# A change to a kernel

A Trainium2 kernel in raw Bass. Each change is traced through the code before it is run; then its result is given, and at the end why.

## The inputs

From the reference program:

~~~python
D_MODEL = 1024
BATCH = 1
SEQ = 1024
DEPTH = 1
SB_HEADS = 8
SB_HEAD_DIM = 64
SB_WIDTH = SB_HEADS * SB_HEAD_DIM
MLA_HEADS = 4
MLA_NOPE_DIM = 128
MLA_ROPE_DIM = 64
MLA_QK_DIM = MLA_NOPE_DIM + MLA_ROPE_DIM
MLA_V_DIM = 128
MLA_Q_RANK = 384
MLA_KV_RANK = 256
MLA_WIDTH = MLA_HEADS * MLA_V_DIM
MIX_WIDTH = SB_WIDTH + MLA_WIDTH
IN_PROJ_WIDTH = 3 * SB_WIDTH + MLA_Q_RANK + MLA_KV_RANK + MLA_ROPE_DIM
D_FF = -(-8 * D_MODEL // (3 * 256)) * 256
N_MOD = 6
BLOCK_Q = 128
ROPE_THETA = 10000.0
EPS = 1e-6
kernel_name = "hymba_sb_mla_adaln_layer"
_drawn_inputs = setup_inputs
def setup_inputs(seed: int = 0) -> dict:
    key = jax.random.key(seed)
    ks = jax.random.split(key, 24)
    f32 = jnp.float32
    def w(k, shape, fan_in):
        return jax.random.normal(k, shape, f32) * (fan_in ** -0.5)
    def gain(k, n):
        return 1.0 + 0.01 * jax.random.normal(k, (DEPTH, n), f32)
    x = jax.random.normal(ks[0], (BATCH, SEQ, D_MODEL), f32)
    c = jax.random.normal(ks[1], (BATCH, D_MODEL), f32)
    offsets = jax.random.randint(ks[2], (BATCH, 1), 0, 512, dtype=jnp.int32)
    positions = offsets + jnp.arange(SEQ, dtype=jnp.int32)[None, :]
    return {
        "x": x,
        "c": c,
        "positions": positions,
        "w_ada": w(ks[3], (DEPTH, D_MODEL, N_MOD * D_MODEL), D_MODEL) * 0.5,
        "b_ada": 0.01 * jax.random.normal(ks[4], (DEPTH, N_MOD * D_MODEL), f32),
        "norm_attn": gain(ks[5], D_MODEL),
        "norm_ffn": gain(ks[6], D_MODEL),
        "w_in": w(ks[7], (DEPTH, D_MODEL, IN_PROJ_WIDTH), D_MODEL),
        "q_a_norm": gain(ks[8], MLA_Q_RANK),
        "w_q_up": w(ks[9], (DEPTH, MLA_Q_RANK, MLA_HEADS * MLA_QK_DIM), MLA_Q_RANK),
        "kv_a_norm": gain(ks[10], MLA_KV_RANK),
        "w_kv_up": w(ks[11], (DEPTH, MLA_KV_RANK, MLA_HEADS * (MLA_NOPE_DIM + MLA_V_DIM)), MLA_KV_RANK),
        "q_norm": gain(ks[12], MLA_QK_DIM),
        "k_nope_norm": gain(ks[13], MLA_NOPE_DIM),
        "k_rope_norm": gain(ks[14], MLA_ROPE_DIM),
        "out_norm_sb": gain(ks[15], SB_WIDTH),
        "out_norm_mla": gain(ks[16], MLA_WIDTH),
        "w_out": w(ks[17], (DEPTH, MIX_WIDTH, D_MODEL), MIX_WIDTH),
        "w_gate": w(ks[18], (DEPTH, D_MODEL, D_FF), D_MODEL),
        "w_up": w(ks[19], (DEPTH, D_MODEL, D_FF), D_MODEL),
        "w_down": w(ks[20], (DEPTH, D_FF, D_MODEL), D_FF),
    }
def setup_inputs(seed=0):
    import zlib
    import numpy as np
    out = dict(_drawn_inputs(seed))
    spreads = {}
    factors = {'b_ada': 3.931,
     'norm_attn': 8.0,
     'norm_ffn': 8.0,
     'q_a_norm': 8.0,
     'kv_a_norm': 8.0,
     'q_norm': 8.0,
     'k_nope_norm': 8.0,
     'k_rope_norm': 8.0,
     'out_norm_sb': 8.0,
     'out_norm_mla': 8.0}
    for name, (base, spread) in spreads.items():
        noise = np.random.default_rng([zlib.crc32(name.encode()), seed]).standard_normal(out[name].shape)
        drawn = base * np.exp(spread * noise) if base else spread * noise
        out[name] = __import__('jax').numpy.asarray(drawn.astype(out[name].dtype))
    for name, factor in factors.items():
        out[name] = (out[name] * factor).astype(out[name].dtype)
    return out
~~~

## The kernel

This version passes the check below. Parts that the changes do not touch are left out, as marked.

~~~python
import numpy as np
from contextlib import ExitStack
import concourse.bass as bass
from concourse import mybir
F32 = mybir.dt.float32
F32R = mybir.dt.float32r
BF16 = mybir.dt.bfloat16
I32 = mybir.dt.int32
ALU = mybir.AluOpType
ACT = mybir.ActivationFunctionType
AX = mybir.AxisListType
P = 128
S = 1024
D = 1024
NT = S // P
KD = D // P
SBH, SBD = 8, 64
MH, NOPE, ROPE, VD = 4, 128, 64, 128
# ... lines 19 to 23 left out
HALF = ROPE // 2
NEG = -1e30
PRIME = 2
C_C, C_B, C_GA, C_GF, C_QA, C_KVA, C_KN = 0, 8, 56, 64, 72, 75, 77
C_ON = 78
NCOL = 86
R_Q, R_KR, R_FREQ = 0, QK, QK + ROPE
NROW = R_FREQ + HALF
# ... lines 32 to 51 left out
class Chain:
    def __init__(self, eng, sem):
        self.eng, self.sem, self.base, self.n, self.at = eng, sem, 0, 0, 0
# ... lines 55 to 60 left out
    def begin(self, i, per):
        self.base, self.n = self.base + self.n, 0
        self.at = self.base + i * per
    def end(self, times, per):
        assert self.n == per, (self.n, per)
        self.base, self.n = self.base + times * per, 0
        self.at = self.base
ORDER0 = [7, 1, 5, 3, 2, 4, 0, 6]
ORDER1 = [1, 3, 0, 2, 4, 5, 6, 7]
UNITS = [(e, i) for e in range(2) for i in ORDER0]
NU = len(UNITS)
LAG = 3
NM, NS = MH // 2 * NU, SBH // 2 * NU
WARM = 40
BLOCKS = [NT - i for _, i in UNITS]
# ... lines 76 to 82 stand in the diff
HEAD_DMAS = 5
OUT_GROUP = 4
# ... lines 85 to 89 left out
def build(nc, xT, cols_d, rows_d, pos_d, ada1_d, ada2_d, win_d, qup_d, kvup_d, wout_d, gu_d, down_d, x2_d, t_d, out_d):
    ctx = ExitStack()
    base = 16512
    def at(name, shape, dt, kb):
        return nc.alloc_sbuf_tensor_at(name, shape, dt, offset=base + int(kb * 1024))
# ... lines 95 to 99 left out
    cols = at("cols", [P, NCOL], F32, 2.0)
# ... lines 101 to 103 left out
    trig = at("trig", [P, NT, 2, HALF], F32, 4.125)
# ... lines 105 to 134 left out
    lowT = at("lowT", [P, 6, S], F32, 82)
# ... lines 136 to 141 left out
    ang = at("ang", [P, NT, 2, HALF], F32, 190)
    turns = at("turns", [P, NT, 2, HALF], F32, 192)
# ... lines 144 to 147 left out
    UQH = at("UQH", [P, 3, MH * QK], F32R, 106)
    UQL = at("UQL", [P, 3, MH * QK], F32R, 115)
    UKH = at("UKH", [P, 2, D], F32R, 124)
    UKL = at("UKL", [P, 2, D], F32R, 132)
    LH = [at(f"LH{s}", [P, 5, P], F32R, 10 + 2.5 * s) for s in range(2)]
    LL = [at(f"LL{s}", [P, 5, P], F32R, 15 + 2.5 * s) for s in range(2)]
# ... lines 154 to 156 left out
    rope_c = at("rope_c", [P, 5, 2, HALF], F32, 31)
    rope_s = at("rope_s", [P, 5, 2, HALF], F32, 32.25)
    QN = at("QN", [P, MH, S], F32, 142)
    KN = at("KN", [P, MH, S], F32, 158)
    VM = at("VM", [P, NT, MH * VD], F32, 174)
    QRK = at("QRK", [P, 3, S], F32, 190)
# ... lines 163 to 170 stand in the diff
    mkL = [at(f"mkL{e}", [P, S], F32R, 118 + 16 * e) for e in range(2)]
    mrH = [at("mrH0", [P, S], F32R, 138), at("mrH1", [P, S], F32R, 142)]
    mrL = [at("mrL0", [P, S], F32R, 202), at("mrL1", [P, S], F32R, 158)]
    o_mla = at("o_mla", [P, NT, MH * VD], F32, 82)
    pairQH = at("pairQH", [P, S], F32R, 106)
# ... lines 176 to 183 stand in the diff
    left = [at(f"left{s}", [P, S + 8], F32, 158 + 4.5 * s) for s in range(2)]
    wT = [at(f"wT{s}", [P, S], F32, 167 + 4 * s) for s in range(2)]
# ... lines 186 to 223 left out
    ps = ctx.enter_context(nc.psum_tensor("ps", [P, 8, 512], F32))
    def pair(b, n=S):
        return ps[:, b:b + 2, :].rearrange("p b n -> p (b n)")[:, 0:n]
# ... lines 227 to 233 stand in the diff
        h2L_done h2f_done silu_done t_done x_s x_h x_l g_s g_h g_l g_mm g_s1 g_c g_silu g_t
        d_h d_l th_done tl_done d_tile d_mm xres_in y_done y_out""".split()
    sem = {n: ctx.enter_context(nc.semaphore(n)) for n in names}
# ... lines 237 to 242 left out
    head_in = [ctx.enter_context(nc.semaphore(f"head_in{e}")) for e in range(2)]
    raw_in = [ctx.enter_context(nc.semaphore(f"raw_in{k}")) for k in range(2)]
# ... lines 245 to 250 stand in the diff
        return o_sb[:, ORDER0.index(tt), :]
    def by_heads(ap):
# ... lines 253 to 263 left out
    def half(hf):
        return slice(512 * hf, 512 * hf + 512)
# ... lines 266 to 272 left out
    def repeat(eng, n, body):
        if n == 1:
            body(0)
        else:
            with eng.Fori(0, n) as i:
                body(i)
    @block.sync
    def _(sp):
# ... lines 281 to 285 left out
        sp.dma_start(cols[:], cols_d).then_inc(sem["small_in"], 16)
# ... lines 287 to 298 left out
        for t0, n in SEGMENTS:
            def body(i, t0=t0, step=step):
                for u in range(2):
                    load_raw(t0 + 2 + 2 * i + u, t0 + u, i, one(win_d[bass.ds(t0 + 2 + 2 * i + u, 1)].rearrange("o p n -> p o n")))
                sp.wait_ge(sem["ada_acc"], step + i + 1)
                sp.dma_start(ada2[:], one(ada2_d[bass.ds(step + i, 1)].rearrange("o p n -> p o n"))).then_inc(sem["ada2_in"], 16)
            repeat(sp, n, body)
# ... lines 306 to 310 left out
        for r in range(N_T + N_V, N_IN + N_UP):
            if r in UP_RAW:
                k = UP_RAW.index(r)
                load_raw(r, r, 0, qup_d[k] if k < 3 else kvup_d[k - 3])
            else:
                load_raw(r, r, 0, win_d[N_T + (WIN_RAW.index(r) - N_T) % N_V])
        def stack_head(p, e):
            own, other = slice(64 * e, 64 * e + 64), slice(64 - 64 * e, 128 - 64 * e)
            sp.wait_ge(sem["s_h"], 2 * p + 2)
            sp.wait_ge(sem["s_l"], 2 * p + 2)
            for dst, src in ((headQ[e][own, :], pairQH[own, :]), (headQ[e][other, :], pairQL[own, :]), (headKH[e][own, :], pairKH[own, :]),
                             (headKH[e][other, :], pairKH[own, :]), (headKL[e][own, :], pairKL[own, :])):
# ... lines 323 to 334 left out
        with sp.Fori(0, N_OUT // 2 - 1) as i:
            for u in range(2):
                r = raw_index(H_OUT) + 2 + u
                load_raw(r + 2 * i, r, i, one(wout_d[bass.ds(2 + u + 2 * i, 1)].rearrange("o p n -> p o n")))
# ... lines 339 to 351 left out
        def store_t(f):
            if f < N_STD:
                sp.wait_ge(sem["t_done"], f + 1 + PRIME)
# ... lines 355 to 391 left out
    def _(pool):
        for n in ("q_r", "rk_done"):
            pool.sem_inc(sem[n], PRIME)
# ... lines 395 to 425 left out
        def head_rsqrt(i):
            for u in range(2):
                tt = 2 * i + u
                pool.wait_ge(sem["q_ms"], tt + 1)
                nc.gpsimd.tensor_tensor(rstd[:, u, 0:4], qms[:, u, 0:4], nhalf[:, 0:4], ALU.pow).then_inc(sem["q_r"], 1)
# ... lines 431 to 438 stand in the diff
        for e, u in ((0, NU + 7), (1, 2 * NU - 1)):
            pool.wait_ge(sem["m_qk"], after(u))
# ... lines 441 to 443 left out
        for s in range(2):
            pool.memset(left[s][:, 0:1], 1.0).then_inc(sem["left_one"], 1)
        pool.wait_ge(sem["left_one"], 2)
        pool.wait_ge(sem["n_ms"], 1)
        nc.gpsimd.tensor_tensor(nrs[:], nms[:], nhalf[:, 0:NT], ALU.pow).then_inc(sem["n_r"], 1)
        for hf in range(2):
            pool.wait_ge(sem["o_ms"], hf + 1)
            t = slice(4 * hf, 4 * hf + 4)
# ... lines 452 to 468 left out
    def _(act):
        for n in ("in_evac", "lh_done", "q_sq", "k_sq", "kv_free", "k_scaled", "t_act", "m_exp", "m_ta", "s_nb", "s_b", "s_ta", "silu_done"):
            act.sem_inc(sem[n], PRIME)
        A = nc.scalar.activation
        def split(h, par, i):
# ... lines 474 to 476 left out
            A(WH[par % 2][:], raw[r % 2][:], ACT.Copy).then_inc(sem["split_h"], 1)
        act.wait_ge(sem["small_in"], 48)
        A(silu_c[:], cols[:, C_C:C_C + KD], ACT.Silu).then_inc(sem["silu_c_done"], 1)
        act.wait_ge(sem["silu_zero"], 1)
        A(silu_w[:, :, 0:1], cols[:, C_C:C_C + KD].unsqueeze(2), ACT.Silu).then_inc(sem["silu_c_done"], 1)
# ... lines 482 to 489 left out
        A(trig[:], ang[:], ACT.Sin).then_inc(sem["trig_done"], 1)
# ... lines 491 to 495 left out
        def in_tile(t, par, i, dst, last=False):
# ... lines 497 to 499 left out
            A(dst, pair(2 * (par % 2)), ACT.Copy).then_inc(sem["in_evac"], 1)
        def in_pair(t0, i):
            for u in range(2):
                t = t0 + 2 * i + u
                dst = one(lowT[:, bass.ds(t, 1), :]) if t0 < 6 else qkT[:, t - 6, :]
                in_tile(t, t0 + u, i, dst)
        split(2, 2, 0)
        in_tile(0, 0, 0, lowT[:, 0, :], last=True)
        in_tile(1, 1, 0, lowT[:, 1, :], last=True)
        repeat(act, 2, lambda i: in_pair(2, i))
        in_pair(6, 0)
        def low_square(k):
            if k >= 3:
                act.wait_ge(sem["low_add"], k - 2)
            A(sql[k if k < 3 else k - 2][:], lowT[:, k, :], ACT.Square).then_inc(sem["low_sq"], 1)
# ... lines 515 to 521 left out
        def value_out(tt):
            act.wait_ge(sem["v_mm"], tt - tt // 4 + 1)
            A(VS[:, tt, :], ps[:, tt % 4, :], ACT.Copy).then_inc(sem["v_even"], 1)
# ... lines 525 to 529 left out
        def up_split(k):
            r = UP_RAW[k]
            act.wait_ge(raw_in[r % 2], 16 * (r // 2 + 1))
            dst, src = (UQH[:, k, :], raw[r % 2][:, 0:MH * QK]) if k < 3 else (UKH[:, k - 3, :], raw[r % 2][:])
            A(dst, src, ACT.Copy).then_inc(sem["split_h"], 1)
# ... lines 535 to 539 left out
        up_split(3)
        up_split(4)
        value_out(4)
# ... lines 543 to 553 stand in the diff
            A(work[s][:, 0:MH * QK].rearrange("p (b n) -> p b n", b=2), ps[:, 0:2, 0:384], ACT.Square).then_inc(sem["q_sq"], 1)
            if not last:
                low_split(tt + 1, 1 - s)
            act.wait_ge(sem["kv_mm"], after(tt))
            act.wait_ge(sem["k_ms"], tt)
            kv = ps[:, 2:4, :].rearrange("p b (h c n) -> p (b h) c n", h=2, c=2)
            A(ksq[:, 0:512].rearrange("p (h n) -> p h n", h=MH), kv[:, :, 0, :], ACT.Square).then_inc(sem["k_sq"], 1)
# ... lines 561 to 567 stand in the diff
            act.wait_ge(sem["kv_free"], 3 * tt + 3 + PRIME)
            for h in range(MH):
                o = 768 if h == 0 else 896 + 128 * h
                A(work[s][:, o:o + P], work[s][:, o:o + P], ACT.Copy, scale=rstd[:, s, 4 + h:5 + h]).then_inc(sem["k_scaled"], 1)
        def one3(ap):
            return ap.rearrange("p o (h n) -> p (o h) n", h=MH)
# ... lines 574 to 585 stand in the diff
            dst, src = {"r": (mrH[p], QRK[:, p, t]), "q": (mqH[e], QN[:, 2 * p + e, t]), "k": (mkH[e], KN[:, 2 * p + e, t])}[what]
            A(dst[:, t], src, ACT.Copy).then_inc(sem["m_h"], 1)
        def first_split(t):
            for what in "rqk":
                mla_split(what, 0, 0, t)
        def next_split(what, p, e):
            if what == "stick q":
                stick_q(p)
            elif what == "stick k":
                stick_k(p)
            else:
                mla_split(what, p, e)
# ... lines 598 to 612 stand in the diff
            n = G0[v] * P
            A(pmT[v % 2][:, 0:n], ps[:, 4, 0:n], ACT.Copy).then_inc(sem["m_ta"], 1)
        def stick_copy(u):
# ... lines 616 to 619 left out
            A(wT[v % 2][:, 0:n], pair(4, n), ACT.Copy).then_inc(sem["s_ta"], 1)
        def stick_q(p):
# ... lines 622 to 625 left out
            A(pairQH[:], qkT[:, p, :], ACT.Copy).then_inc(sem["s_h"], 1)
        def stick_k(p):
            A(pairKH[:], qkT[:, 4 + p, :], ACT.Copy).then_inc(sem["s_h"], 1)
        def mla_squares(tt):
            A(junk[:], o_mla[:, tt, :], ACT.Square, accum_out=nss[:, tt:tt + 1]).then_inc(sem["n_sq"], 1)
        def mla_scale(tt):
            A(o_mla[:, tt, :], o_mla[:, tt, :], ACT.Copy, scale=nrs[:, tt:tt + 1]).then_inc(sem["n_scaled"], 1)
        def mla_high(g):
            hf, c = MLA_GROUPS[g]
            act.wait_ge(sem["n_mm"], g + 1)
            A(mixH[4 + c][:, half(hf)], ps[:, MLA_BANK[g], :], ACT.Copy, scale=cols[:, C_ON + 4 + c:C_ON + 5 + c]).then_inc(sem["n_h"], 1)
# ... lines 637 to 644 left out
        def stick_high(g):
            hf, c = STICK_GROUPS[g]
            act.wait_ge(sem["o_mm"], g + 1)
            A(mixH[c][:, half(hf)], ps[:, STICK_BANK[c], :], ACT.Copy, scale=cols[:, C_ON + c:C_ON + c + 1]).then_inc(sem["mix_h"], 1)
        def mla_step(u):
# ... lines 650 to 652 left out
            act.wait_ge(sem["m_tr"], after(u - 2))
            A(pm[v % 2][:, 0:n], pair(2 * (v % 2), n), ACT.Exp, bias=nmx[:, v:v + 1], scale=QK ** -0.5,
# ... lines 655 to 660 stand in the diff
            i, v = divmod(u, NU)
            last = i == SBH // 2 - 1
# ... lines 663 to 709 left out
        for tt in range(4):
            A(stick_heads(tt), stick_heads(tt), ACT.Copy, scale=ors[:, tt:tt + 1]).then_inc(sem["o_scaled"], 1)
# ... lines 712 to 715 left out
        def out_tile(t, par, i):
# ... lines 717 to 719 left out
            A(sq2[par % 2][:], one(x2[:, bass.ds(t, 1), :]), ACT.Square).then_inc(sem["x2_sq"], 1)
# ... lines 721 to 726 left out
        repeat(act, N_OUT // 2 - 2, out_pair)
# ... lines 728 to 752 left out
        def sum_high(k, dst, src):
            act.wait_ge(sem["x_s"], k + 1)
            A(dst, src[:], ACT.Copy).then_inc(sem["x_h"], 1)
# ... lines 756 to 762 left out
        def slot_high(u, q):
            if q in (Q_G1, Q_G2, Q_U2):
                act.wait_ge(sraw_in[u % 2], 16 * (u // 2 + 1))
            else:
                act.wait_ge(sem["g_s"], 4 * u + (Q_S1, Q_S3, Q_S2, Q_S4).index(q) + 1)
            A(slH[q][:], operand(u, q), ACT.Copy).then_inc(sem["g_h"], 1)
# ... lines 769 to 775 left out
        A(h2H[:, 0:4, 512:S], tB[:], ACT.Copy).then_inc(sem["x_h"], 1)
        for u in range(NSU):
            for q in range(NQ):
                act.wait_ge(sem["g_mm"], NQ * u + q + 1)
                if q == Q_G1:
                    if u:
                        act.wait_ge(sem["g_c"], 5 * (u - 1) + 1)
                    A(s1[:], ps[:, B_A, :], ACT.Copy).then_inc(sem["g_s1"], 1)
# ... lines 784 to 795 left out
        def down_split(d):
# ... lines 797 to 801 left out
            A(TH[d % 2][:], traw[d % 2][:], ACT.Copy).then_inc(sem["th_done"], 1)
            act.wait_ge(d_in[d % 2], 16 * (d // 2 + 1))
            A(dWH[d % 2][:], draw[d % 2][:], ACT.Copy).then_inc(sem["d_h"], 1)
# ... lines 805 to 807 left out
    def _(dve):
        for n in ("q_free", "kr_free", "work_done", "t_dve", "m_max", "m_nm", "m_tv", "m_o", "s_scan", "s_wd", "s_o", "t_done", "ll_done", "x2_done", "sqa_done"):
            dve.sem_inc(sem[n], PRIME)
        V = nc.vector
        ch = Chain(dve, sem["dve"])
# ... lines 813 to 841 left out
        def wsplit(h, par):
            r = raw_index(par)
            dve.wait_ge(sem["split_h"], h + (r - par) + 1)
            V.tensor_tensor(WL[par % 2][:], raw[r % 2][:], WH[par % 2][:], ALU.subtract).then_inc(sem["split_l"], 1)
# ... lines 846 to 858 left out
        V.tensor_scalar(ms[:, 0, :], rss[:], 1.0 / D, EPS, ALU.mult, ALU.add).then_inc(sem["stat_ms"], 1)
        wsplit(0, 0)
        dve.wait_ge(sem["stat_r"], 1)
        for hf in range(2):
            t = slice(4 * hf, 4 * hf + 4)
            V.tensor_tensor(diag1[:, t, :], ident[:].unsqueeze(1).broadcast_to([P, 4, P]), rms[:, 0, t].unsqueeze(2).broadcast_to([P, 4, P]), ALU.mult).then_inc(sem["stat_diag"], 1)
        wsplit(1, 1)
        def scale_shift(g):
# ... lines 867 to 871 left out
            V.scalar_tensor_tensor(a1[:, j], mod1[:, 8 + 2 * g:10 + 2 * g], 1.0, cols[:, C_GA + 2 * g:C_GA + 2 * g + 2], ALU.add, ALU.mult).then_inc(sem["a1_done"], 1)
        def normalize(j):
            V.tensor_tensor(x_in[:, j, :], x_in[:, j, :], pair(6), ALU.mult).then_inc(sem["xr_done"], 1)
        def h_low(j):
            dve.wait_ge(sem["hH_done"], j + 1)
            dve.wait_ge(sem["h_done"], j + 1)
            V.tensor_tensor(hL[:, j, :], x_in[:, j, :], hH[:, j, :], ALU.subtract).then_inc(sem["hL_done"], 1)
# ... lines 879 to 898 left out
        def ada_step(step):
            dve.wait_ge(sem["ada2_in"], 16 * (step + 1))
            dve.wait_ge(sem["ada_acc"], step + 1)
            V.scalar_tensor_tensor(acc2[:], ada2[:], silu_c[:, bass.ds(step, 1)], acc2[:], ALU.mult, ALU.add).then_inc(sem["ada_acc"], 1)
        wsplit(2, 2)
        ada_step(0)
        repeat(dve, 2, lambda i: in_pair(2, i, i + 1))
# ... lines 906 to 908 left out
        for k, (b, n) in enumerate(((6, QR), (4, KVR))):
            dve.wait_ge(sem["low_mm"], k + 1)
            ch(V.reduce_sum(lss[:, k, :], pair(b).rearrange("p (t n) -> p t n", t=NT), axis=AX.X))
            ch.sync()
            V.tensor_scalar(ms[:, 1 + k, :], lss[:, k, :], 1.0 / n, EPS, ALU.mult, ALU.add).then_inc(sem["stat_ms"], 1)
# ... lines 914 to 917 left out
        for k in range(5):
            g = 0 if k < 3 else 1
            dve.wait_ge(sem["stat_bc"], 3 + g)
            V.scalar_tensor_tensor(lowT[:, k, :], lowT[:, k, :], cols[:, C_QA + k:C_QA + k + 1], pair(4 + 2 * g), ALU.mult, ALU.mult).then_inc(sem["low_done"], 1)
# ... lines 922 to 925 left out
        def value_out(tt):
            if tt % 4 == 3:
                dve.wait_ge(sem["pe_tile"], after(N_T + tt))
            else:
                dve.wait_ge(sem["v_mm"], tt - tt // 4 + 1)
            V.tensor_copy(VS[:, tt, :], ps[:, tt % 4, :]).then_inc(sem["v_odd"], 1)
# ... lines 932 to 934 left out
        def up_split(k):
            r = UP_RAW[k]
            dve.wait_ge(sem["split_h"], r + 1)
            if k < 3:
                V.tensor_tensor(UQL[:, k, :], raw[r % 2][:, 0:MH * QK], UQH[:, k, :], ALU.subtract).then_inc(sem["split_l"], 1)
            else:
                V.tensor_tensor(UKL[:, k - 3, :], raw[r % 2][:], UKH[:, k - 3, :], ALU.subtract).then_inc(sem["split_l"], 1)
# ... lines 942 to 952 left out
        ch(V.tensor_tensor(mod2[:], mod2[:], cols[:, C_B + 16:C_B + 48], ALU.add))
        ch.sync()
        ch(V.scalar_tensor_tensor(a2[:], mod2[:, 16:24], 1.0, cols[:, C_GF:C_GF + KD], ALU.add, ALU.mult))
# ... lines 956 to 958 left out
        up_split(4)
        value_out(5)
# ... lines 961 to 970 stand in the diff
            ch(V.reduce_sum(ssq[:, s, 0:4], w[:, 0:MH * QK].rearrange("p (h n) -> p h n", h=MH), axis=AX.X))
            ch.sync()
            V.tensor_scalar(qms[:, s, 0:4], ssq[:, s, 0:4], 1.0 / QK, EPS, ALU.mult, ALU.add).then_inc(sem["q_ms"], 1)
            if not last:
                low_split(tt + 1, 1 - s)
            dve.wait_ge(sem["q_r"], after(tt))
            for h in range(MH):
                o = QK * (h % 2)
                V.scalar_tensor_tensor(w[:, QK * h:QK * (h + 1)], ps[:, h // 2, o:o + QK], rstd[:, s, h:h + 1], rows[:, R_Q:R_Q + QK],
                                       ALU.mult, ALU.mult).then_inc(sem["q_free"], 1)
            dve.wait_ge(sem["k_sq"], 2 * tt + 2 + PRIME)
            ch(V.reduce_sum(ssq[:, s, 4:8], ksq[:, 0:512].rearrange("p (h n) -> p h n", h=MH), axis=AX.X))
            ch(V.reduce_sum(ssq[:, s, 8:9], ksq[:, 512:576], axis=AX.X))
            ch.sync()
            V.tensor_scalar(qms[:, s, 4:8], ssq[:, s, 4:8], 1.0 / NOPE, EPS, ALU.mult, ALU.add)
            V.tensor_scalar(qms[:, s, 8:9], ssq[:, s, 8:9], 1.0 / ROPE, EPS, ALU.mult, ALU.add).then_inc(sem["k_ms"], 1)
            if not first:
                turn_out(tt - 1)
            dve.wait_ge(sem["rk_done"], after(tt))
            V.scalar_tensor_tensor(w[:, 896:960], ps[:, 7, 64:128], rstd[:, s, 8:9], rows[:, R_KR:R_KR + ROPE], ALU.mult, ALU.mult).then_inc(sem["kr_free"], 1)
            dve.wait_ge(sem["kr_free"], after(tt))
            dve.wait_ge(sem["q_free"], 4 * tt + 4 + PRIME)
# ... lines 993 to 999 stand in the diff
            ch(V.tensor_tensor(rot[s][:, 0:5, HALF:ROPE], rope_c[:, :, 1, :], rope_s[:, :, 0, :], ALU.add))
            ch.sync()
            V.tensor_copy(rot[s][:, 5, :], rot[s][:, 4, :]).then_inc(sem["work_done"], 1)
# ... lines 1003 to 1018 stand in the diff
            V.tensor_tensor(lo[:, t], x, hi[:, t], ALU.subtract).then_inc(sem["m_l"], 1)
        def first_split(k, t):
            for n, what in enumerate("rqk"):
                mla_split(what, 0, 0, k + n, t)
        def next_split(what, p, e):
            if what == "stick q":
                stick_q(p)
            elif what == "stick k":
# ... lines 1027 to 1040 stand in the diff
                dve.wait_ge(sem["m_av"], after(i * NU + v - 2))
                n0, n = G0[v] * P, BLOCKS[v] * P
                V.tensor_copy(pmT[v % 2][:, n0:n], ps[:, 5, 0:n - n0]).then_inc(sem["m_tv"], 1)
        def stick_q(p):
            dve.wait_ge(sem["s_h"], 2 * p + 1)
            V.tensor_tensor(pairQL[:], qkT[:, p, :], pairQH[:], ALU.subtract).then_inc(sem["s_l"], 1)
        def stick_k(p):
            dve.wait_ge(sem["s_h"], 2 * p + 2)
            V.tensor_tensor(pairKL[:], qkT[:, 4 + p, :], pairKH[:], ALU.subtract).then_inc(sem["s_l"], 1)
        def maxima(done, recips):
            return min(done, NM) + recips + PRIME
        def mla_finish(u):
# ... lines 1053 to 1057 left out
            V.tensor_scalar(o_mla[:, qt, (2 * p + e) * VD:(2 * p + e + 1) * VD], ps[:, 6 + k % 2, 0:VD], rden[:, k:k + 1], None, ALU.mult).then_inc(sem["m_o"], 1)
        def mla_step(u):
# ... lines 1060 to 1063 left out
            dve.wait_ge(sem["m_max"], maxima(u + 1, max(0, u - 3)))
            V.tensor_scalar(nmx[:, v:v + 1], mx[:, v:v + 1], -(QK ** -0.5), None, ALU.mult).then_inc(sem["m_nm"], 1)
            if u >= 2:
# ... lines 1067 to 1072 stand in the diff
            i, k = divmod(u, NU)
            bank, c = stick_out(i, k)
            if last_head(i, k):
                dve.wait_ge(sem["s_av"], after(u))
                V.tensor_copy(stick_heads(ORDER1[k - NT])[:, (SBH - 1) * SBD:], ps[:, bank, 0:SBD]).then_inc(sem["s_o"], 1)
            elif k % OUT_GROUP == OUT_GROUP - 1:
# ... lines 1079 to 1082 left out
        def stick_step(u):
# ... lines 1084 to 1088 left out
            V.tensor_tensor_scan(left[v % 2][:, 1:n], omb[v % 2][:, 0:n - 1], omb[v % 2][:, 0:n - 1], 1.0, ALU.mult, ALU.bypass).then_inc(sem["s_scan"], 1)
            if u < 2:
                mla_copy(MH // 2 - 1, NU - 2 + u)
            dve.wait_ge(sem["s_b"], after(u))
            dve.wait_ge(sem["s_scan"], after(u))
            V.tensor_tensor(beta[v % 2][:, 0:n], beta[v % 2][:, 0:n], left[v % 2][:, 0:n], ALU.mult).then_inc(sem["s_wd"], 1)
# ... lines 1095 to 1104 left out
            if i == SBH // 2 - 2 and v == NT + 2:
                dve.wait_ge(sem["n_sq"], NT)
                V.tensor_scalar(nms[:], nss[:], 1.0 / 512, EPS, ALU.mult, ALU.add).then_inc(sem["n_ms"], 1)
            if last and v >= NU - 2:
                mla_low(v - NU + 2)
        def mla_low(g):
            hf, c = MLA_GROUPS[g]
            dve.wait_ge(sem["n_h"], g + 1)
            V.scalar_tensor_tensor(mixL[4 + c][:, half(hf)], ps[:, MLA_BANK[g], :], cols[:, C_ON + 4 + c:C_ON + 5 + c], mixH[4 + c][:, half(hf)],
                                   ALU.mult, ALU.subtract).then_inc(sem["n_l"], 1)
        def stick_mean_squares(hf):
            dve.wait_ge(sem["o_sq"], 4 * hf + 4)
            t = slice(4 * hf, 4 * hf + 4)
            V.tensor_scalar(oms[:, t], oss[:, t], 1.0 / 512, EPS, ALU.mult, ALU.add).then_inc(sem["o_ms"], 1)
        def stick_low(g):
            hf, c = STICK_GROUPS[g]
            dve.wait_ge(sem["mix_h"], g + 1)
            V.scalar_tensor_tensor(mixL[c][:, half(hf)], ps[:, STICK_BANK[c], :], cols[:, C_ON + c:C_ON + c + 1], mixH[c][:, half(hf)],
                                   ALU.mult, ALU.subtract).then_inc(sem["mix_l"], 1)
        for u in range(NM):
            mla_step(u)
        dve.wait_ge(sem["left_one"], 2)
# ... lines 1127 to 1140 left out
        for tt in range(4, NT):
            V.tensor_scalar(stick_heads(tt), stick_heads(tt), ors[:, tt:tt + 1], None, ALU.mult).then_inc(sem["o_scaled"], 1)
# ... lines 1143 to 1146 left out
        def out_tile(t, par, b):
# ... lines 1148 to 1150 left out
            xt = one(x2[:, bass.ds(t, 1), :])
            V.scalar_tensor_tensor(xt, pair(b), mod2[:, bass.ds(t, 1)], xt, ALU.mult, ALU.add).then_inc(sem["x2_done"], 1)
# ... lines 1153 to 1162 left out
        def half_residual(k):
# ... lines 1164 to 1170 left out
            V.scalar_tensor_tensor(xt, ps[:, 2 * u + hf, :], mod2[:, KD - 2 + u:KD - 1 + u], xt, ALU.mult, ALU.add).then_inc(sem["x2_half"], 1)
# ... lines 1172 to 1176 left out
        def modulate_half(n):
            if n < 2 * KD:
# ... lines 1179 to 1181 left out
                V.scalar_tensor_tensor(h2f[:, j, 512 * hf:512 * hf + 512], x2[:, j, 512 * hf:512 * hf + 512], a2[:, j:j + 1], ps[:, 6 + hf, :], ALU.mult, ALU.mult).then_inc(sem["xn2_done"], 1)
            if n >= 1:
# ... lines 1184 to 1186 left out
                V.scalar_tensor_tensor(h2L[:, j, t], h2f[:, j, t], mod2[:, 8 + j:9 + j], h2H[:, j, t], ALU.add, ALU.subtract).then_inc(sem["h2L_done"], 1)
        def half_means(hf):
# ... lines 1189 to 1192 left out
            V.tensor_scalar(ms[:, 3, t], rss[:, t], 1.0 / D, EPS, ALU.mult, ALU.add).then_inc(sem["stat_ms"], 1)
# ... lines 1194 to 1217 left out
        def std_gate(f):
            dve.wait_ge(sem["silu_done"], after(f))
            dve.wait_ge(sem["pe_tile"], after(H_GU + 2 * f + 1))
            V.tensor_tensor(gs[f][:], pair(4 * f + 2), gs[f][:], ALU.mult).then_inc(sem["t_done"], 1)
        dve.wait_ge(sem["h2f_done"], 2 * KD)
        V.tensor_tensor(tA[:], block_of(0, 1), block_of(0, 0), ALU.subtract).then_inc(sem["x_s"], 1)
        dve.wait_ge(sem["x_s"], 1)
        V.tensor_tensor(tB[:], block_of(1, 1), tA[:], ALU.subtract).then_inc(sem["x_s"], 1)
        dve.wait_ge(sem["x_h"], 1)
        V.tensor_tensor(t1L[:], tA[:], t1H[:], ALU.subtract).then_inc(sem["x_l"], 1)
# ... lines 1228 to 1230 left out
        V.tensor_tensor(tA[:], block_of(1, 0), tB[:], ALU.subtract).then_inc(sem["x_s"], 1)
        wsplit(H_GU + 3, H_GU + 3)
        dve.wait_ge(sem["x_h"], 2)
        V.tensor_tensor(t2L[:], tB[:], t2H[:], ALU.subtract).then_inc(sem["x_l"], 1)
        dve.wait_ge(sem["x_l"], 2)
        V.tensor_tensor(tB[:], block_of(1, 1), block_of(0, 1), ALU.subtract).then_inc(sem["x_s"], 1)
        dve.wait_ge(sem["x_h"], 3)
        dve.wait_ge(t_out[0], 16)
        V.tensor_tensor(t4L[:], tA[:], t4H[:], ALU.subtract).then_inc(sem["x_l"], 1)
        def weight_sums(u):
# ... lines 1241 to 1243 left out
            V.tensor_tensor(ssum[:, 2, :], w[:, 0, 0, :], w[:, 1, 0, :], ALU.subtract).then_inc(sem["g_s"], 1)
            dve.wait_ge(sem["g_s"], 4 * u + 1)
            V.tensor_tensor(ssum[:, 1, :], ssum[:, 0, :], w[:, 0, 0, :], ALU.subtract).then_inc(sem["g_s"], 1)
            dve.wait_ge(sem["g_s"], 4 * u + 3)
            V.tensor_tensor(ssum[:, 3, :], w[:, 0, 1, :], ssum[:, 1, :], ALU.subtract).then_inc(sem["g_s"], 1)
        def slot_low(u, q):
            if u < NSU:
                dve.wait_ge(sem["g_h"], NQ * u + q + 1)
                V.tensor_tensor(slL[q][:], operand(u, q), slH[q][:], ALU.subtract).then_inc(sem["g_l"], 1)
# ... lines 1253 to 1260 left out
        V.tensor_tensor(h2L[:, 0:4, 512:S], tB[:], h2H[:, 0:4, 512:S], ALU.subtract).then_inc(sem["x_l"], 1)
        def finish_t(u):
            dve.wait_ge(sem["g_silu"], 2 * u + 2)
            V.tensor_tensor(tst[u % 2][:, 512:S], c22[:], sg2[:], ALU.mult).then_inc(sem["g_t"], 1)
        for u in range(NSU):
# ... lines 1266 to 1288 left out
            V.tensor_tensor(tst[u % 2][:, 0:512], c21[:], sg1[:], ALU.mult).then_inc(sem["g_t"], 1)
# ... lines 1290 to 1293 left out
        def down_split(d):
            dve.wait_ge(sem["th_done"], d + 1)
            V.tensor_tensor(TL[d % 2][:], traw[d % 2][:], TH[d % 2][:], ALU.subtract).then_inc(sem["tl_done"], 1)
            dve.wait_ge(sem["d_h"], d + 1)
            V.tensor_tensor(dWL[d % 2][:], draw[d % 2][:], dWH[d % 2][:], ALU.subtract).then_inc(sem["d_l"], 1)
        def result(hf, o):
# ... lines 1300 to 1303 left out
            V.scalar_tensor_tensor(yst[:, o, :], ps[:, O_BANK[o], :], mod2[:, 24 + o:25 + o], xres[:, o, :], ALU.mult, ALU.add).then_inc(sem["y_done"], 1)
# ... lines 1305 to 1318 left out
    def _(pe):
        for n in ("pe_tile", "q_mm", "kv_mm", "tr_done", "m_qk", "m_tr", "m_av", "s_qk", "s_tr", "s_av"):
            pe.sem_inc(sem[n], PRIME)
# ... lines 1322 to 1335 left out
        def half_chunk(s, b, hf, j, XH, XL, first=0, last=KD - 1):
# ... lines 1337 to 1345 left out
        for tt in range(NT):
# ... lines 1347 to 1398 left out
        repeat(pe, 2, lambda i: in_pair(2, i))
# ... lines 1400 to 1412 left out
        def value_slot(n):
            h, half_pass, c = N_T + n, n // N_V, n % N_V
            pe.wait_ge(sem["split_l"], raw_index(h) + 1)
            for b in range(4):
# ... lines 1417 to 1419 left out
                if n == N_V:
                    pe.wait_ge(sem["v_odd" if b % 2 else "v_even"], b // 2 + 1)
                x = slice(t * P, t * P + P)
# ... lines 1423 to 1425 left out
                if c == N_V - 1 and b < 3:
                    last.then_inc(sem["v_mm"], 1)
# ... lines 1428 to 1444 left out
        def turn(tt, s):
            pe.wait_ge(sem["work_done"], after(tt))
            pe.wait_ge(sem["k_scaled"], 4 * tt + 4 + PRIME)
            pe.wait_ge(sem["t_act"], 2 * tt + PRIME)
            pe.wait_ge(sem["t_dve"], after(tt - 1))
            w = work[s]
            for h in range(MH):
# ... lines 1452 to 1456 left out
            last.then_inc(sem["tr_done"], 1)
        def up_tile(tt, s, first=False):
            pe.wait_ge(sem["ll_done"], after(tt))
            pe.wait_ge(sem["q_free"], 4 * tt + PRIME)
            for k in range(3):
                for c in range(2):
                    last = three(ps[:, c, 0:384], LH[s][:, k, :], LL[s][:, k, :], UQH[:, k, 384 * c:384 * (c + 1)], UQL[:, k, 384 * c:384 * (c + 1)], k == 0, k == 2)
            last.then_inc(sem["q_mm"], 1)
            pe.wait_ge(sem["kv_free"], 3 * tt + PRIME)
            for k in range(2):
                for c in range(2):
                    last = three(ps[:, 2 + c, :], LH[s][:, 3 + k, :], LL[s][:, 3 + k, :], UKH[:, k, 512 * c:512 * (c + 1)], UKL[:, k, 512 * c:512 * (c + 1)], k == 0, k == 1)
            pe.wait_ge(sem["kr_free"], after(tt - 1))
            nc.tensor.transpose(ps[:, 7, 0:P], krT(tt), ident[:]).then_inc(sem["kv_mm"], 1)
# ... lines 1471 to 1477 stand in the diff
            up_tile(tt, tt % 2, first=(tt == 0))
        turn(NT - 1, 1)
        pe.wait_ge(sem["q_free"], 4 * NT + PRIME)
        pe.wait_ge(sem["kv_free"], 3 * NT + PRIME)
        def mla_scores(p, e, q0, out, k0, w, diagonal):
            q, k = slice(q0, q0 + P), slice(k0, k0 + w)
            three(out, mqH[e][:, q], mqL[e][:, q], mkH[e][:, k], mkL[e][:, k], True, False)
            last = three(out, mrH[p][:, q], mrL[p][:, q], KRH[e][:, k], KRL[e][:, k], False, not diagonal)
# ... lines 1486 to 1488 left out
        def stick_scores(p, e, q0, out, k0, w, diagonal):
            q, k = slice(q0, q0 + P), slice(k0, k0 + w)
            mm(out, headQ[e][:, q], headKH[e][:, k], start=True, stop=False)
            last = mm(out, headQ[e][:, q], headKL[e][:, k], start=False, stop=not diagonal)
# ... lines 1493 to 1502 left out
        def mla_turn(i, v):
# ... lines 1504 to 1506 left out
            pe.wait_ge(sem["m_tv"], i * NG1 + G1_BEFORE[v] + PRIME)
# ... lines 1508 to 1511 left out
        def mla_values(i, v):
# ... lines 1513 to 1516 left out
            if b > 1:
                pe.wait_ge(sem["m_tv"], i * NG1 + G1_BEFORE[v + 1] + PRIME)
            for k in range(b):
                last = mm(ps[:, 6 + v % 2, 0:VD], pmT[v % 2][:, k * P:(k + 1) * P],
                          VM[:, qt + k, (2 * i + e) * VD:(2 * i + e + 1) * VD], start=(k == 0), stop=(k == b - 1))
# ... lines 1522 to 1529 left out
        def stick_values(i, v):
# ... lines 1531 to 1535 left out
            elif v % OUT_GROUP == 0:
# ... lines 1537 to 1539 left out
                last = mm(ps[:, bank, c:c + SBD], wT[v % 2][:, k * P:(k + 1) * P],
                          VS[:, qt + k, (2 * i + e) * SBD:(2 * i + e + 1) * SBD], start=(k == 0), stop=(k == b - 1))
# ... lines 1542 to 1554 stand in the diff
                pe.wait_ge(*(head_in[0], 16 * HEAD_DMAS * (i + 1)))
            elif v == NU // 2:
                pe.wait_ge(*(head_in[1], 16 * HEAD_DMAS * (i + 1)))
            if u == 0:
                pe.wait_ge(sem["sk_zero"], 1)
            elif u == NU // 2:
                pe.wait_ge(sem["sk_zero"], 2)
        MLA_TURNS = {-4: (0, 1), -3: (2,), -2: (3,)}
        def mla_mix(g):
# ... lines 1564 to 1567 left out
            if bank in MLA_BANK[:g]:
                pe.wait_ge(sem["n_l"], g - MLA_BANK[:g][::-1].index(bank))
            elif bank == 5:
# ... lines 1571 to 1576 left out
        def scores(n):
# ... lines 1578 to 1582 left out
            elif n < NM + NS:
# ... lines 1584 to 1590 left out
        def turned(n):
            if n < NM:
                mla_turn(n // NU, n % NU)
            else:
                u = n - NM
                if u == 0:
                    pe.wait_ge(sem["m_ta"], after(NM - 1))
                    pe.wait_ge(sem["m_tv"], 2 * NG1 + PRIME)
                stick_turn(u // NU, u % NU)
        def values(n):
            if n < NM:
                mla_values(n // NU, n % NU)
            else:
                u = n - NM
                if u == 0:
                    pe.wait_ge(sem["m_o"], after(NM - 2))
# ... lines 1607 to 1614 stand in the diff
        pe.wait_ge(sem["t_dve"], after(NT - 1))
        for n in range(NM + NS):
# ... lines 1617 to 1625 left out
        def stick_mix(g):
# ... lines 1627 to 1629 left out
            if hf == 0:
                pe.wait_ge(sem["n_l"], 8 - MLA_BANK[::-1].index(bank))
# ... lines 1632 to 1667 left out
        repeat(pe, N_OUT // 2 - 2, out_pair)
# ... lines 1669 to 1808 left out
~~~

## The check

Each version is built for the chip and then run in the instruction-level simulator with its race detector on. The run must end, and the outputs must be finite and agree with the reference within bounds. A version can fail by a data race, a semaphore race, a deadlock, NaN or inf, wrong values, a read of memory that it has not written, or a refusal by the build. The simulator fills memory that was never written with NaN and refuses most reads of bytes that still belong to an earlier tile.

## Change 1, to the kernel above

~~~diff
--- before.py
+++ after.py
@@ -76,7 +76,7 @@
 G0 = [(b + 1) // 2 for b in BLOCKS]
 G1_BEFORE = [sum(b > 1 for b in BLOCKS[:k]) for k in range(NU + 1)]
 NG1 = G1_BEFORE[NU]
-SPLIT_AT = {(0, 1): ("q", 0, 1), (0, 3): ("k", 0, 1), (0, 9): ("r", 1, 0), (0, 10): ("q", 1, 0), (0, 12): ("k", 1, 0),
+SPLIT_AT = {(0, 2): ("q", 0, 1), (0, 4): ("k", 0, 1), (0, 9): ("r", 1, 0), (0, 10): ("q", 1, 0), (0, 12): ("k", 1, 0),
             (1, 1): ("q", 1, 1), (1, 3): ("k", 1, 1), (1, 10): ("stick q", 0, 0), (1, 12): ("stick k", 0, 0)}
 SPLIT_ORDER = [("r", 0, 0), ("q", 0, 0), ("k", 0, 0)] * 2 + list(SPLIT_AT.values())
 SB_Q, SB_K, SB_OUT = 4, 6, 11
@@ -163,8 +163,8 @@
     VS = at("VS", [P, NT, SBH * SBD], F32, 66)
     pm = [at(f"pm{s}", [P, S], F32, 10 + 4 * s) for s in range(2)]
     pmT = [at(f"pmT{s}", [P, S], F32, 18 + 4 * s) for s in range(2)]
-    KRH = [at("KRH0", [P, S], F32R, 26), at("KRH1", [P, S], F32R, 98)]
-    KRL = [at("KRL0", [P, S], F32R, 30), at("KRL1", [P, S], F32R, 102)]
+    KRH = [at("KRH0", [P, S], F32R, 98), at("KRH1", [P, S], F32R, 26)]
+    KRL = [at("KRL0", [P, S], F32R, 102), at("KRL1", [P, S], F32R, 30)]
     mqH = [at(f"mqH{e}", [P, S], F32R, 106 + 16 * e) for e in range(2)]
     mqL = [at(f"mqL{e}", [P, S], F32R, 110 + 16 * e) for e in range(2)]
     mkH = [at(f"mkH{e}", [P, S], F32R, 114 + 16 * e) for e in range(2)]
@@ -176,8 +176,8 @@
     pairQL = at("pairQL", [P, S], F32R, 110)
     pairKH = at("pairKH", [P, S], F32R, 114)
     pairKL = at("pairKL", [P, S], F32R, 118)
-    headQ = [at("headQ0", [P, S], F32R, 26), at("headQ1", [P, S], F32R, 122)]
-    headKH = [at("headKH0", [P, S], F32R, 30), at("headKH1", [P, S], F32R, 126)]
+    headQ = [at("headQ0", [P, S], F32R, 98), at("headQ1", [P, S], F32R, 122)]
+    headKH = [at("headKH0", [P, S], F32R, 102), at("headKH1", [P, S], F32R, 126)]
     headKL = [at("headKL0", [P, S], F32R, 138), at("headKL1", [P, S], F32R, 130)]
     beta = [at(f"beta{s}", [P, S], F32, 142 + 4 * s) for s in range(2)]
     omb = [at(f"omb{s}", [P, S], F32, 150 + 4 * s) for s in range(2)]
@@ -227,7 +227,7 @@
     names = """small_in pool_const trig_args trig_done silu_c_done x_sq x_add x_turned stat_ms stat_r stat_diag stat_bc silu_zero ada_part acc1_done mod1_mm a1_done
         xr_done h_done hH_done hL_done split_h split_l pe_tile in_evac ada2_in ada_acc mod2_mm mod2_sum low_sq low_add low_mm low_done
         dve lh_done ll_done q_mm kv_mm q_sq k_sq q_ms q_r k_ms q_free kr_free rk_done kv_free k_scaled work_done tr_done
-        t_act t_dve v_mm v_even v_odd low_over kr_zero left_one kr_h kr_l
+        t_act t_dve v_mm v_even v_odd kr_zero left_one kr_h kr_l
         m_h m_l m_qk m_max m_nm m_exp m_tr m_ta m_tv m_av m_o
         sk_zero s_h s_l s_qk s_nb s_b s_scan s_wd s_tr s_ta s_av s_o
         n_sq n_ms n_r n_scaled n_mm n_h n_l o_sq o_ms o_r o_scaled o_mm mix_h mix_l x2_in sqa_zero sqa_done x2_done x2_half half_mm x2_sq x2_spill r2_mm xn2_done h2H_done
@@ -245,6 +245,9 @@
     block = ctx.enter_context(nc.Block())
     def after(n):
         return n + 1 + PRIME
+    def token_tile(m):
+        return slice((NT - 1 - m) * P, (NT - m) * P)
+    EARLY, LATE = slice(P, S), slice(0, P)
     def one(ap):
         return ap.rearrange("p o n -> p (o n)")
     def stick_heads(tt):
@@ -431,8 +434,13 @@
                 pool.wait_ge(sem["k_ms"], tt + 1)
                 nc.gpsimd.tensor_tensor(rstd[:, u, 4:9], qms[:, u, 4:9], nhalf[:, 0:5], ALU.pow).then_inc(sem["rk_done"], 1)
         repeat(pool, NT // 2, head_rsqrt)
-        pool.wait_ge(sem["low_over"], 1)
         for e in range(2):
+            if e == 0:
+                pool.wait_ge(sem["ll_done"], after(NT - 1))
+                pool.wait_ge(sem["kv_mm"], after(NT - 1))
+                pool.wait_ge(sem["rk_done"], after(NT - 1))
+            else:
+                pool.wait_ge(sem["tr_done"], after(NT - 1))
             o = 64 * (1 - e)
             pool.memset(KRH[e][o:o + 64, :].bitcast(F32), 0.0).then_inc(sem["kr_zero"], 1)
             pool.memset(KRL[e][o:o + 64, :].bitcast(F32), 0.0).then_inc(sem["kr_zero"], 1)
@@ -543,11 +551,11 @@
         value_out(6)
         def low_split(tt, s):
             act.wait_ge(sem["kv_mm"], after(tt - 2))
-            A(LH[s][:], lowT[:, 0:5, bass.ds(tt * P, P)], ACT.Copy).then_inc(sem["lh_done"], 1)
+            A(LH[s][:], lowT[:, 0:5, token_tile(tt)], ACT.Copy).then_inc(sem["lh_done"], 1)
         def turn_out(tt):
             act.wait_ge(sem["tr_done"], after(tt))
-            A(QN[:, :, bass.ds(tt * P, P)], ps[:, 4, :].rearrange("p (h n) -> p h n", h=MH), ACT.Copy).then_inc(sem["t_act"], 1)
-            A(QRK[:, :, bass.ds(tt * P, P)], ps[:, 6, 0:3 * P].rearrange("p (h n) -> p h n", h=3), ACT.Copy).then_inc(sem["t_act"], 1)
+            A(QN[:, :, token_tile(tt)], ps[:, 4, :].rearrange("p (h n) -> p h n", h=MH), ACT.Copy).then_inc(sem["t_act"], 1)
+            A(QRK[:, :, token_tile(tt)], ps[:, 6, 0:3 * P].rearrange("p (h n) -> p h n", h=3), ACT.Copy).then_inc(sem["t_act"], 1)
         def up_tile(tt, s, first=False, last=False):
             act.wait_ge(sem["q_mm"], after(tt))
             act.wait_ge(sem["tr_done"], after(tt - 2))
@@ -561,7 +569,7 @@
             A(ksq[:, 512:576], ps[:, 7, 64:128], ACT.Square).then_inc(sem["k_sq"], 1)
             A(work[s][:, 768:896], kv[:, 0, 0, :], ACT.Copy).then_inc(sem["kv_free"], 1)
             A(work[s][:, 1024:1408].rearrange("p (h n) -> p h n", h=3), kv[:, 1:MH, 0, :], ACT.Copy).then_inc(sem["kv_free"], 1)
-            A(one3(VM[:, bass.ds(tt, 1), :]), kv[:, :, 1, :], ACT.Copy).then_inc(sem["kv_free"], 1)
+            A(one3(VM[:, NT - 1 - tt:NT - tt, :]), kv[:, :, 1, :], ACT.Copy).then_inc(sem["kv_free"], 1)
             if not first:
                 turn_out(tt - 1)
             act.wait_ge(sem["rk_done"], after(tt))
@@ -574,12 +582,8 @@
         act.wait_ge(sem["pe_tile"], after(N_IN - 1))
         act.wait_ge(sem["split_l"], N_IN + N_UP)
         low_split(0, 0)
-        up_tile(0, 0, first=True)
-        def up_pair(i):
-            for u in range(2):
-                up_tile(1 + 2 * i + u, (1 + u) % 2)
-        repeat(act, 3, up_pair)
-        up_tile(NT - 1, 1, last=True)
+        for m in range(NT):
+            up_tile(m, m % 2, first=(m == 0), last=(m == NT - 1))
         def mla_split(what, p, e, t=slice(0, S)):
             if p:
                 act.wait_ge(sem["m_qk"], after(NU * (p - 1) + (7 if e == 0 else NU - 1)))
@@ -598,15 +602,13 @@
         act.wait_ge(sem["ll_done"], after(NT - 1))
         act.wait_ge(sem["t_act"], 2 * (NT - 1) + PRIME)
         act.wait_ge(sem["t_dve"], after(NT - 2))
-        first_split(slice(0, S - P))
+        act.wait_ge(sem["kv_mm"], after(NT - 1))
+        def rope_key_high(e, t):
+            o = slice(64 * e, 64 * e + 64)
+            A(KRH[e][o, t], QRK[o, 2, t], ACT.Copy).then_inc(sem["kr_h"], 1)
+        first_split(EARLY)
+        rope_key_high(0, EARLY)
         turn_out(NT - 1)
-        act.wait_ge(sem["t_act"], 2 * NT + PRIME)
-        act.wait_ge(sem["t_dve"], after(NT - 1))
-        act.sem_inc(sem["low_over"], 1)
-        first_split(slice(S - P, S))
-        for e in range(2):
-            o = 64 * e
-            A(KRH[e][o:o + 64, :], QRK[o:o + 64, 2, :], ACT.Copy).then_inc(sem["kr_h"], 1)
         def mla_copy(u, v):
             act.wait_ge(sem["m_tr"], after(u))
             act.wait_ge(sem["m_av"], after(u - 2))
@@ -655,6 +657,13 @@
               accum_out=den[:, v:v + 1]).then_inc(sem["m_exp"], 1)
             if u >= 2:
                 mla_copy(u - 2, (u - 2) % NU)
+            if u == 0:
+                act.wait_ge(sem["t_act"], 2 * NT + PRIME)
+                act.wait_ge(sem["t_dve"], after(NT - 1))
+                first_split(LATE)
+                rope_key_high(0, LATE)
+            if u == 1:
+                rope_key_high(1, slice(0, S))
             if (p, v) in SPLIT_AT:
                 next_split(*SPLIT_AT[p, v])
         def stick_step(u):
@@ -961,10 +970,10 @@
         value_out(7)
         def low_split(tt, s):
             dve.wait_ge(sem["lh_done"], after(tt))
-            V.tensor_tensor(LL[s][:], lowT[:, 0:5, bass.ds(tt * P, P)], LH[s][:], ALU.subtract).then_inc(sem["ll_done"], 1)
+            V.tensor_tensor(LL[s][:], lowT[:, 0:5, token_tile(tt)], LH[s][:], ALU.subtract).then_inc(sem["ll_done"], 1)
         def turn_out(tt):
             dve.wait_ge(sem["tr_done"], after(tt))
-            V.tensor_scalar(KN[:, :, bass.ds(tt * P, P)], ps[:, 5, :].rearrange("p (h n) -> p h n", h=MH), cols[:, C_KN:C_KN + 1], None, ALU.mult).then_inc(sem["t_dve"], 1)
+            V.tensor_scalar(KN[:, :, token_tile(tt)], ps[:, 5, :].rearrange("p (h n) -> p h n", h=MH), cols[:, C_KN:C_KN + 1], None, ALU.mult).then_inc(sem["t_dve"], 1)
         def up_tile(tt, s, first=False, last=False):
             w = work[s]
             dve.wait_ge(sem["q_sq"], after(tt))
@@ -993,7 +1002,7 @@
             x = w[:, 0:5 * QK].rearrange("p (h n) -> p h n", h=5)[:, :, NOPE:QK].rearrange("p h (c n) -> p h c n", c=2)
             for c, dst in ((0, rope_c), (1, rope_s)):
                 for hv in range(2):
-                    tab = one(trig[:, bass.ds(tt, 1), c, :]).unsqueeze(1).broadcast_to([P, 5, HALF])
+                    tab = trig[:, NT - 1 - tt, c, :].unsqueeze(1).broadcast_to([P, 5, HALF])
                     ch(V.tensor_tensor(dst[:, :, hv, :], x[:, :, hv, :], tab, ALU.mult))
             ch.sync()
             ch(V.tensor_tensor(rot[s][:, 0:5, 0:HALF], rope_c[:, :, 0, :], rope_s[:, :, 1, :], ALU.subtract))
@@ -1003,16 +1012,8 @@
         dve.wait_ge(sem["trig_done"], 1)
         dve.wait_ge(sem["pe_tile"], after(N_IN - 1))
         low_split(0, 0)
-        up_tile(0, 0, first=True)
-        def up_pair(i):
-            for u in range(2):
-                up_tile(1 + 2 * i + u, (1 + u) % 2)
-        UPC = 9
-        with dve.Fori(0, 3) as i:
-            ch.begin(i, 2 * UPC)
-            up_pair(i)
-        ch.end(3, 2 * UPC)
-        up_tile(NT - 1, 1, last=True)
+        for m in range(NT):
+            up_tile(m, m % 2, first=(m == 0), last=(m == NT - 1))
         def mla_split(what, p, e, k, t=slice(0, S)):
             dve.wait_ge(sem["m_h"], k + 1)
             lo, x, hi = {"r": (mrL[p], QRK[:, p, t], mrH[p]), "q": (mqL[e], QN[:, 2 * p + e, t], mqH[e]), "k": (mkL[e], KN[:, 2 * p + e, t], mkH[e])}[what]
@@ -1027,14 +1028,13 @@
                 stick_k(p)
             else:
                 mla_split(what, p, e, SPLIT_ORDER.index((what, p, e)))
-        first_split(0, slice(0, S - P))
+        def rope_key_low(e, k, t):
+            o = slice(64 * e, 64 * e + 64)
+            dve.wait_ge(sem["kr_h"], k)
+            V.tensor_tensor(KRL[e][o, t], QRK[o, 2, t], KRH[e][o, t], ALU.subtract).then_inc(sem["kr_l"], 1)
+        first_split(0, EARLY)
+        rope_key_low(0, 1, EARLY)
         turn_out(NT - 1)
-        first_split(3, slice(S - P, S))
-        dve.wait_ge(sem["low_over"], 1)
-        for e in range(2):
-            o = 64 * e
-            dve.wait_ge(sem["kr_h"], e + 1)
-            V.tensor_tensor(KRL[e][o:o + 64, :], QRK[o:o + 64, 2, :], KRH[e][o:o + 64, :], ALU.subtract).then_inc(sem["kr_l"], 1)
         def mla_copy(i, v):
             if BLOCKS[v] > 1:
                 dve.wait_ge(sem["m_tr"], after(i * NU + v))
@@ -1067,6 +1067,11 @@
                 mla_copy((u - 2) // NU, (u - 2) % NU)
             if u >= 3:
                 mla_finish(u - 3)
+            if u == 0:
+                first_split(3, LATE)
+                rope_key_low(0, 2, LATE)
+            if u == 1:
+                rope_key_low(1, 3, slice(0, S))
             if (p, v) in SPLIT_AT:
                 next_split(*SPLIT_AT[p, v])
         def stick_output(u):
@@ -1471,7 +1476,7 @@
             if not first:
                 turn(tt - 1, 1 - s)
         def krT(tt):
-            return lowT[:, 5, bass.ds(tt * P, P)]
+            return lowT[:, 5, token_tile(tt)]
         for n in ("v_even", "v_odd"):
             pe.wait_ge(sem[n], NT // 2)
         for tt in range(NT):
@@ -1542,13 +1547,20 @@
             last.then_inc(sem["s_av"], 1)
         def mla_ready(u):
             p, v = divmod(u, NU)
-            if v == 0:
+            if u == 0:
+                pe.wait_ge(sem["m_l"], 3)
+                pe.wait_ge(sem["kr_zero"], 2)
+                pe.wait_ge(sem["kr_l"], 1)
+            elif u == ORDER0.index(0):
+                pe.wait_ge(sem["m_l"], 6)
+                pe.wait_ge(sem["kr_l"], 2)
+            elif v == 0:
                 pe.wait_ge(sem["m_l"], 6 + 5 * p)
             elif v == NU // 2:
                 pe.wait_ge(sem["m_l"], 8 + 5 * p)
             if u == NU // 2:
                 pe.wait_ge(sem["kr_zero"], 4)
-                pe.wait_ge(sem["kr_l"], 2)
+                pe.wait_ge(sem["kr_l"], 3)
         def stick_ready(u):
             i, v = divmod(u, NU)
             if v == 0:
@@ -1607,8 +1619,6 @@
                 elif u == OUT_GROUP:
                     pe.wait_ge(sem["m_o"], after(NM - 1))
                 stick_values(u // NU, u % NU)
-        pe.wait_ge(sem["kr_zero"], 2)
-        pe.wait_ge(sem["kr_l"], 1)
         scores(0)
         scores(1)
         pe.wait_ge(sem["t_act"], 2 * NT + PRIME)
~~~

### Trace

1. The hunks, in order.
- SPLIT_AT: the q and k splits of head 1 move from steps 1 and 3 to 2 and 4.
- KRH0/KRL0 move to 98/102 and KRH1/KRL1 to 26/30; headQ0/headKH0 move to 98/102.
- `low_over` goes; `token_tile`, `EARLY = slice(P, S)` and `LATE = slice(0, P)` appear.
- Pool: the zero memsets get per-e waits.
- ACT and DVE: up tiles address tile NT-1-m (lowT, QN, QRK, KN, VM, trig), and their loops are unrolled. EARLY splits come before `turn_out(NT - 1)`; LATE splits and head 1's rope key move into `mla_step` 0 and 1.
- PE: krT is reversed, and `mla_ready` gets finer waits that replace the two before `scores(0)`.

2. Does the reversal stay consistent? With NT=8, m=0 is columns 896:1024, m=3 is 512:640, m=7 is 0:128. LH and LL read `lowT[:, 0:5, token_tile(tt)]`, krT reads row 5 there, and QN, QRK and KN are written there. VM is written at `NT - 1 - tt:NT - tt`, tile 7 at m=0 and tile 0 at m=7. The table is `trig[:, NT - 1 - tt, c, :]`, [P,32], then unsqueezed and broadcast to [P,5,32]. rstd, qms and work go by step or parity on all sides. Every tile-indexed access printed in the up phase is flipped, so values land where they did.

3. Does unrolling break counts? Steps 0 and 7 already ran outside the loop. Waits such as `after(tt - 2)` take 1 at m=0, 4 at m=3, 8 at m=7; totals stay 8 per counter plus PRIME. Chain's call and sync are left out, but `up_tile(0, ...)` used them outside `begin`, where `end` leaves `at = base`. UPC has no other printed use. Parity `m % 2` equals the old `(1 + u) % 2` for m=1+2i+u, and step 7 stays at 1. PE's loop was `range(NT)` with `tt % 2` already.

4. Is LATE data needed before it is split? ORDER0 = [7,1,5,3,2,4,0,6]; a unit with query tile qt reads tiles qt to 7 (`VM[:, qt + k, ...]`). Units 0 to 5 use tiles 7,1,5,3,2,4, all at columns ≥128. Tile 0 first occurs at u=6, which is `ORDER0.index(0)`, where PE waits `m_l` 6 and `kr_l` 2. For u=0, `m_l` 3 and `kr_l` 1 cover r, q, k and the head-0 rope key over 128:1024, and `kr_zero` 2 covers the zero half of both. Unit 7 follows in PE order. At u=8, `m_l` 8, `kr_zero` 4 and `kr_l` 3 hold.

5. Are EARLY sources complete? ACT waits `t_act` 2·7+2=16 and `t_dve` after(6)=9, which are steps 0 to 6, tiles 7 to 1. DVE reads QN and QRK only behind `m_h` or `kr_h`, which ACT raises after those waits. For LATE, ACT waits `t_act` 18 and `t_dve` 10, and DVE follows `m_h` 4 to 6 and `kr_h` 2. The full-width head-1 key is read at u=1, after the same waits.

6. Semaphore counts. ACT raises m_h as EARLY 1-3, LATE 4-6 at step 0, then q(0,1) as 7 at step 2 and k(0,1) as 8 at step 4; SPLIT_ORDER's indices 0-7 match. kr_h is 1 before the steps, 2 at step 0, 3 at step 1; `rope_key_low` waits exactly 1, 2, 3. One engine raises each of these, in order. At p=1, u=16 takes the `elif v == 0` branch with 11.

7. Storage at 98 to 106. lowT is 24 KiB from 82, so row 4 is 98-102 and row 5 is 102-106; KRH0 covers row 4 and KRL0 row 5. Could a write hit live lowT? Row 4 is last read by ACT's LH copy and DVE's LL subtract of step 7. Pool waits `ll_done` after(7), and LL waited for `lh_done`. Row 5 is last read by the transpose that itself raises kv_mm, and Pool waits `kv_mm` after(7). ACT waits both before `rope_key_high(0, EARLY)`; DVE's KRL0 write waits `kr_h` 1, so it inherits them. Pool writes partitions 64-127 and ACT/DVE 0-63, so the bytes are disjoint.

8. Storage at 26 to 34. rope_c sits at 31 to 32.25 and rope_s at 32.25 to 33.5; lines 154-156, where work and rot presumably sit, are left out. All three engines write here only after `tr_done` after(7): Pool by its own wait, ACT and DVE by `turn_out(NT - 1)`. That transpose waited `work_done` and `k_scaled`, so DVE's rope work and ACT's scaling had ended.

9. headQ0/headKH0 now lie on KRH0/KRL0, as they did before, just at another address. KRH0's last reader is unit NU+7. The stack DMA waits s_h and s_l; ACT's stick q waits are in lines 622-625, left out, but pairQH at 106 is also mqH0, whose last reader is the same unit. o_mla ends at 98. Whether a buffer in lines 186-223 uses 98-106 late in the stick phase cannot be seen.

10. Is there a cycle? ACT step 0's Exp needs nmx from DVE step 0, raised before DVE's `first_split(3, LATE)`; DVE then waits m_h 4, which ACT raises after Exp 0 without needing DVE again. Step 1 has the same shape. PE's `scores(0)` needs `kr_l` 1, raised before any step. The later wait for `t_act` 18 needs ACT's `turn_out(7)`, whose `tr_done` PE raised in `turn(NT - 1, 1)` earlier. Pool's e=1 memset needs that same `tr_done`. Scores run two ahead, so unit 8 needs DVE step 4, which needs m_tr and m_av of units 2 and below; the driving loop is partly left out, but this lag is ample.

11. PSUM: `scores(0)` and `scores(1)` use banks 0-3, freed by `q_free` and `kv_free`, while the last turn_out reads 4, 5 and 6. PE writes bank 4 for units only after t_act and t_dve, so the PSUM rule against two engines in one bank and quadrant holds. Reads of bank 7 ended before `work_done`.

12. The split into early and late columns lets ACT write mqH0[:, 0:128] while PE reads columns ≥128: disjoint bytes. mrH1 at 142 lies on QN row 0, written at (0,9) long after LATE q at step 0; mrL1 at 158 on KN row 0 likewise. Engine operands are the same kinds as before, with both inputs of `rope_key_low` starting at the same partition.

13. Weighing: no fault found. The riskiest new access is KRL0 over krT's row, closed by `pool.wait_ge(sem["kv_mm"], after(NT - 1))` and ACT's wait on the same count. The residue is an unseen buffer at 98-106 in the stick phase. The forecast is a pass.

Verdict before the run: it passes the check (chance of passing: 84 in 100).

### Result

The version passed the check. It also gave the right result on a Trainium2 chip.

## Why change 1 passed

A near version failed with a data race:

~~~text
RaceCondition: Serialization hazard (Pool instruction with Q7 core 4 writing SBUF partitions 64-79 then Pool instruction with Q7 core 0 writing SBUF partitions 64-79): the earlier instruction is Pool instruction #39 and engine Pool is only synchronized with Pool instructions through #38 when the current instruction issues; two Q7 cores both reading, or both writing, the same 16 SBUF partitions at the same time can corrupt data and hang the Pool engine (seen on trn2 hardware). Make the Pool engine wait for the earlier instruction's completion before it issues the current one.
Earlier instruction:
[cut]
~~~

From that version to this one:

~~~diff
--- before.py
+++ after.py
@@ -439,4 +439,5 @@
                 pool.wait_ge(sem["ll_done"], after(NT - 1))
                 pool.wait_ge(sem["kv_mm"], after(NT - 1))
+                pool.wait_ge(sem["rk_done"], after(NT - 1))
             else:
                 pool.wait_ge(sem["tr_done"], after(NT - 1))
~~~

The easiest break is on Pool. The last instruction of `head_rsqrt` is the pow into `rstd[:, u, 4:9]`, over all partitions from 0, so core 4 writes 64-79. The next is `pool.memset(KRH[e][o:o + 64, :]...)` with e=0, o=64. Cores count from the operand's start partition (a settled fact), so core 0 writes 64-79.

The near version waited only for `ll_done` and `kv_mm` at after(7) = 10. PE's last `kv_mm` needs `kr_free` of step 6, so it covers the `rk_done` pows only through step 6. The last `q_r` pow is covered because Pool waits `k_ms` 8, which DVE raises after `q_r`. Only the last `rk_done` pow stays open, which fits "#39" against "through #38"; that #39 is this pow and the later one the KRH0 memset is likely. `pool.wait_ge(sem["rk_done"], after(NT - 1))` waits for 10 = 2 + 8, all eight pows.

In the starting kernel `pool.wait_ge(sem["low_over"], 1)` protected it: ACT raised `low_over` after `t_act` 18 and `t_dve` 10, which lie behind the last tile's `rk_done`. No chip run of the near version is shown; the hazard is real on trn2.

The trace in hindsight. The forecast was right, but the trace never tested the riskiest place. Step 1 notes that Pool "get per-e waits"; step 7 uses only the `ll_done` and `kv_mm` waits and closes the memory overlap, and the purpose of the `rk_done` wait is not traced. Step 13 therefore names the wrong riskiest access.

Step 3 is false in "totals stay 8 per counter plus PRIME": over eight tiles `q_free` and `k_scaled` gain 32, `kv_free` 24, `t_act` and `k_sq` 16; `k_ms` gains 8 with no PRIME. The counts are still unchanged by the unrolling.

Steps 3, 8, 9 and 10 lean on left-out lines (Chain's body, work and rot, stick q's waits, the driving loop). The passing run shows no fault there in the simulator.

To carry over. When a change replaces the wait before a Pool instruction that starts at another partition, check that Pool still waits for the completion of its own preceding instruction on those partitions, not only for other engines' reads.
